# A change to a kernel

A Trainium2 kernel in Tile. Each change is traced through the code before it is run; then its result is given, and at the end why.

## The inputs

From the reference program:

~~~python
D_MODEL = 1024
BATCH = 1
SEQ = 1024
DEPTH = 1
N_MEM = 256
HEAD_DIM = 64
ATTN_WIDTH = D_MODEL // 2
CONV_WIDTH = D_MODEL // 4
XATTN_WIDTH = D_MODEL // 4
N_ATTN_HEADS = ATTN_WIDTH // HEAD_DIM
N_XATTN_HEADS = 4
XATTN_HEAD_DIM = XATTN_WIDTH // N_XATTN_HEADS
MIX_WIDTH = ATTN_WIDTH + CONV_WIDTH + XATTN_WIDTH
IN_PROJ_WIDTH = 3 * ATTN_WIDTH + 3 * CONV_WIDTH + XATTN_WIDTH
DILATED_PATTERNS = ((128, 1), (512, 4), (2048, 16))
CONV_K = 3
D_FF = 4 * D_MODEL
ROPE_THETA = 10000.0
EPS = 1e-6
NEG_INF = -1e30
kernel_name = "hybrid_dilated_attn_shortconv_memxattn_block"
_drawn_inputs = setup_inputs
def setup_inputs(seed: int = 0) -> dict:
    key = jax.random.key(seed)
    ks = jax.random.split(key, 20)
    f32 = jnp.float32
    def w(k, shape, fan_in):
        return jax.random.normal(k, shape, f32) * (fan_in ** -0.5)
    def gain(k, width):
        return 1.0 + 0.05 * jax.random.normal(k, (DEPTH, width), f32)
    x = jax.random.normal(ks[0], (BATCH, SEQ, D_MODEL), f32)
    mem = jax.random.normal(ks[1], (BATCH, N_MEM, D_MODEL), f32)
    offset = jax.random.randint(ks[2], (BATCH, 1), 0, 1024, dtype=jnp.int32)
    positions = offset + jnp.arange(SEQ, dtype=jnp.int32)[None, :]
    return {
        "x": x,
        "mem": mem,
        "positions": positions,
        "g_pre_mix": gain(ks[3], D_MODEL),
        "g_mem": gain(ks[4], D_MODEL),
        "w_in": w(ks[5], (DEPTH, D_MODEL, IN_PROJ_WIDTH), D_MODEL),
        "w_mem_kv": w(ks[6], (DEPTH, D_MODEL, 2 * XATTN_WIDTH), D_MODEL),
        "conv_w": w(ks[7], (DEPTH, CONV_K, CONV_WIDTH), CONV_K),
        "g_attn_out": gain(ks[8], ATTN_WIDTH),
        "g_conv_out": gain(ks[9], CONV_WIDTH),
        "g_xattn_out": gain(ks[10], XATTN_WIDTH),
        "w_out": w(ks[11], (DEPTH, MIX_WIDTH, D_MODEL), MIX_WIDTH),
        "g_post_mix": gain(ks[12], D_MODEL),
        "g_pre_mlp": gain(ks[13], D_MODEL),
        "w_up": w(ks[14], (DEPTH, D_MODEL, D_FF), D_MODEL),
        "w_down": w(ks[15], (DEPTH, D_FF, D_MODEL), D_FF),
        "g_post_mlp": gain(ks[16], D_MODEL),
    }
def setup_inputs(seed=0):
    import zlib
    import numpy as np
    out = dict(_drawn_inputs(seed))
    spreads = {}
    factors = {'g_conv_out': 3.235, 'g_xattn_out': 2.943}
    for name, (base, spread) in spreads.items():
        noise = np.random.default_rng([zlib.crc32(name.encode()), seed]).standard_normal(out[name].shape)
        drawn = base * np.exp(spread * noise) if base else spread * noise
        out[name] = __import__('jax').numpy.asarray(drawn.astype(out[name].dtype))
    for name, factor in factors.items():
        out[name] = (out[name] * factor).astype(out[name].dtype)
    return out
~~~

## The kernel

This version passes the check below. Parts that the changes do not touch are left out, as marked.

~~~python
import math
from contextlib import ExitStack
import numpy as np
import concourse.bass as bass
import concourse.tile as tile
from concourse import mybir
from concourse._compat import with_exitstack
F = mybir.dt.float32
R = mybir.dt.float32r
I = mybir.dt.int32
AF = mybir.ActivationFunctionType
OP = mybir.AluOpType
PE, ACT, DVE, POOL = (getattr(mybir.EngineType, n) for n in ("PE", "Activation", "DVE", "Pool"))
AX = mybir.AxisListType
PSUM = bass.MemoryType.PSUM
DRAM = bass.MemoryType.DRAM
S = 1024
D = 1024
NS = S // 128
KT = D // 128
FF = 4 * D
NM = 256
EPS = 1e-6
BIG = 1e30
TWO_PI = float(np.float32(2.0 * math.pi))
def turns_chunks():
    from fractions import Fraction
    pi = Fraction(31415926535897932384626433832795028841971693993751, 10 ** 49)
    rest = 1 / (2 * pi)
    out = []
    for n in range(5):
        unit = Fraction(1, 2 ** (14 + 12 * n))
        q = rest // unit
        out.append(float(q * unit))
        rest -= q * unit
    return out
@with_exitstack
def hybrid_block(ctx, tc, x, mem, positions, g_pre_mix, g_mem, w_in, w_mem_kv, conv_w, g_attn_out,
# ... lines 39 to 43 left out
    def pool(name, bufs=1, space=None, side="left"):
        kw = {"space": space} if space is not None else {"side": side, "reuse_waits": "tile"}
        return tc.tile_pool(name=name, bufs=bufs, **kw)
# ... lines 47 to 51 left out
    y_d = dram.tile([S, D], F, name="y_d")
    x1_d = dram.tile([S, D], F, name="x1_d")
    def stage(cols=1024, name="stage"):
        return stg.tile([128, cols], F, name=name, tag="stage")
    def bank(tag, bufs, cols=512):
        return ps.tile([128, cols], F, name=tag, tag=tag, bufs=bufs)
    def mm_bank(cols=512):
        return bank("mm", 2, cols)
    def pt_bank():
        return bank("pt", 2)
    def s_bank():
        return bank("sc", 2)
    def ot_bank():
        return bank("ot", 1)
    def tp_bank():
        return bank("tp", 1)
    def copy(o, i, scale=1.0):
        nc.scalar.activation(o, i, AF.Copy, scale=scale)
    def lo_part(lo, src, hi, scale=None):
        if scale is None:
            nc.vector.tensor_sub(lo, src, hi.bitcast(F))
        else:
            nc.vector.scalar_tensor_tensor(lo, src, scale, hi.bitcast(F), op0=OP.mult, op1=OP.subtract)
    def split(hi, lo, src):
        copy(hi, src)
        lo_part(lo, src, hi)
    def mm3(o, a_hi, a_lo, b_hi, b_lo, first, last):
        nc.tensor.matmul(o, a_hi, b_hi, start=first, stop=False)
        nc.tensor.matmul(o, a_hi, b_lo, start=False, stop=False)
        nc.tensor.matmul(o, a_lo, b_hi, start=False, stop=last)
    ident = consts.tile([128, 128], F, name="ident")
    half_neg = consts.tile([128, 1], F, name="half_neg")
    nc.vector.memset(half_neg, -0.5)
    def bcast_load(dst, src_row, n):
        nc.sync.dma_start(dst, bass.AP(tensor=src_row.tensor, offset=src_row.offset, ap=[[0, 128], [1, n]]))
    def gain(src):
        g = gpool.tile([128, 1024], F, name="gain", tag="gain")
        bcast_load(g, src[0], 1024)
        return g
    def rstd(ss, width):
        n = ss.shape[1]
        ms = small.tile([128, n], F, name="ms", tag="ms")
        widths = width if isinstance(width, (list, tuple)) else [width] * n
        i = 0
        while i < n:
            k = i
            while k < n and widths[k] == widths[i]:
                k += 1
            nc.vector.tensor_scalar(ms[:, i:k], ss[:, i:k], 1.0 / widths[i], EPS, op0=OP.mult, op1=OP.add)
            i = k
        r = small.tile([128, n], F, name="rstd", tag="rstd")
        nc.gpsimd.tensor_tensor(r, ms, half_neg.to_broadcast([128, n]), op=OP.pow)
        return r
    def mean_eps(ss, width):
        e = small.tile([128, 1], F, name="mse", tag="mse", bufs=8)
        nc.vector.tensor_scalar(e, ss, 1.0 / width, EPS, op0=OP.mult, op1=OP.add)
        return e
    def rstd2(ss, width, e):
        ms = small.tile([128, 1], F, name="ms", tag="ms")
        nc.vector.tensor_scalar(ms, ss, 1.0 / width, e, op0=OP.mult, op1=OP.add)
        r = small.tile([128, 1], F, name="rstd", tag="rstd")
        nc.gpsimd.tensor_tensor(r, ms, half_neg, op=OP.pow)
        return r
    def sumsq(acc, src, cols):
        sq = junk.tile([128, 1024], mybir.dt.bfloat16, name="sq", tag="sq")
        nc.scalar.activation(sq[:, :cols], src, AF.Square, accum_out=acc)
    def norm_to(o, src, g, r):
        nc.vector.scalar_tensor_tensor(o, src, r, g, op0=OP.mult, op1=OP.mult)
    def transpose_split(src, hi, lo, col, quads=(0, 1), bank=None):
        for q in quads:
            t = (bank or pt_bank)()
            for i in range(4):
                k = 4 * q + i
                nc.tensor.transpose(t[:, i * 128:(i + 1) * 128], src[:, k * 128:(k + 1) * 128], ident)
            v = t.rearrange("p (k s) -> p k s", k=4)
            split(hi[:, 4 * q:4 * q + 4, col:col + 128], lo[:, 4 * q:4 * q + 4, col:col + 128], v)
# ... lines 128 to 131 left out
    hh = ph.tile([128, KT, S], R, name="hh")
    hl = ph.tile([128, KT, S], R, name="hl")
    apool = ExitStack()
    ac = apool.enter_context(pool("aconst", 1))
    kv = apool.enter_context(pool("kv", 1))
    rp = apool.enter_context(pool("rope", 2))
    pp = apool.enter_context(pool("probs", 1))
    order = [7, 6, 5, 4, 3, 2, 1, 0]
    U, L = slice(0, 64), slice(64, 128)
    NSETS, NP, NT = 5, 4, 3
    pos = kv.tile([NS, 128], I, name="pos", tag="QK", bufs=5)
    extra = kv.tile([128, 256], F, name="extra", tag="QK", bufs=5)
    ones, posf = extra[:1, :128], extra[:NS, 128:]
    invf = ac.tile([128, 32], F, name="invf")
    taps = consts.tile([128, 2, 3], F, name="taps")
    first = consts.tile([128, 1], F, name="first")
    nc.scalar.activation(first, half_neg, AF.Square)
    cos = ac.tile([128, NS, 32], F, name="cos")
    sin = ac.tile([128, NS, 32], F, name="sin")
    XT = {}
    tokens = [x[st * 128:(st + 1) * 128] for st in order] + [mem[t * 128:(t + 1) * 128] for t in range(2)]
    def load_x(n):
        XT[n] = stage(name="xt")
        nc.sync.dma_start(XT[n], tokens[n])
    def load_w(src, c0s, width, n_kt, get=None, later=None, engines=None, lows=None, between={}):
        even = len(c0s) == 3 and c0s[2] - c0s[1] == c0s[1] - c0s[0] > 0
        cols = width * len(c0s)
        engines = engines or [nc.gpsimd]
        res = []
        for k0 in range(0, KT, n_kt):
            raw = get() if get else stage(name="wraw")
            rv = raw[:, :n_kt * cols].rearrange("p (k c) -> p k c", k=n_kt)
            if even:
                step = c0s[1] - c0s[0]
                rows = src[k0 * 128:(k0 + n_kt) * 128, :3 * step].rearrange("(k p) (i c) -> p k i c", p=128, i=3)
                for k in range(n_kt):
                    nc.sync.dma_start(rv[:, k].rearrange("p (i c) -> p i c", i=3),
                                      rows[:, k, :, c0s[0]:c0s[0] + width])
                    between.get(k0 + k, lambda: None)()
            for i, c0 in enumerate(c0s if not even else ()):
                nc.sync.dma_start(rv[:, :, i * width:(i + 1) * width],
                                  src[k0 * 128:(k0 + n_kt) * 128, c0:c0 + width].rearrange(
                                      "(k p) c -> p k c", p=128))
            for k in range(n_kt):
                wt = []
                res.append(wt)
                def cut(rv=rv, k=k, wt=wt, eng=engines[(k0 + k) % len(engines)]):
                    wt.append(pw.tile([128, 384], R, name="wh", tag="wh", bufs=8))
                    wt.append(pw.tile([128, 384], R, name="wl", tag="wl", bufs=8))
                    copy(wt[0][:, :cols], rv[:, k])
                    def low():
                        eng.tensor_sub(wt[1][:, :cols], rv[:, k], wt[0][:, :cols].bitcast(F))
                    if lows is None:
                        low()
                    else:
                        lows.append(low)
                if later is None:
                    cut()
                else:
                    later.append(cut)
        return res
    def load_w_in(j, **kw):
        return load_w(w_in, [128 * j, 512 + 128 * j, 1024 + 128 * j], 128, 2, **kw)
    ROUND = 1.5 * 2.0 ** 23
    def tables():
        def part(pool_, name, tag, bufs):
            return pool_.tile([128, NS, 32], F, name=name, tag=tag, bufs=bufs)
        A, A2 = part(pp, "tabA", "YT", 2), part(pp, "tabA2", "YT", 2)
        T, Ff = part(pp, "tabT", "yo", 1), part(pp, "tabF", "tmp", 1)
        A1 = rp.tile([128, NS, 32], R, name="tabA1", tag="ra", bufs=1)
        Ii = rp.tile([128, NS, 32], I, name="tabI", tag="rb", bufs=1)
        pf = ac.tile([128, NS], F, name="pf")
        v = nc.vector
        a1 = A1.bitcast(F)
        c = turns_chunks()
        full = [128, NS, 32]
        yield v.tensor_copy(posf, pos)
        t = s_bank()
        nc.tensor.transpose(t[:, :NS], posf, ident[:NS, :NS])
        yield v.tensor_copy(pf, t[:, :NS])
        yield v.tensor_mul(A, pf[:, :, None].to_broadcast(full), invf[:, None, :].to_broadcast(full))
        yield v.tensor_copy(A1, A)
        yield v.tensor_sub(A2, A, a1)
        yield v.tensor_scalar(T, a1, c[4], None, op0=OP.mult)
        for a, k in ((A2, 3), (a1, 3), (A2, 2)):
            yield v.scalar_tensor_tensor(T, a, c[k], T, op0=OP.mult, op1=OP.add)
        for a, k in ((a1, 2), (A2, 1), (a1, 1), (A2, 0), (a1, 0)):
            yield v.tensor_scalar(Ii, a, c[k], None, op0=OP.mult)
            yield v.scalar_tensor_tensor(Ff, a, c[k], Ii, op0=OP.mult, op1=OP.subtract)
            yield v.tensor_add(T, T, Ff)
        def reduce():
            v = nc.vector
            for o, shift in ((sin, 0.0), (cos, 0.25)):
                if shift:
                    v.tensor_scalar(T, T, shift, None, op0=OP.add)
                v.tensor_scalar(Ff, T, ROUND, ROUND, op0=OP.add, op1=OP.subtract)
                v.tensor_sub(o, T, Ff)
                v.tensor_scalar(o, o, 0.5, -0.5, op0=OP.min, op1=OP.max)
        reduces.append(reduce)
    reduces = []
    mt_h, mt_l = [], []
    def x_sums(n):
        ss = small.tile([128, 1], F, name="ss", tag="ss")
        sumsq(ss, XT[n], 1024)
        RS[n] = rstd(ss, D)
    def x_norm(n):
        norm_to(XT[n], XT[n], g_tok[n // NS], RS[n])
    def x_turn(n, q):
        t = pt_bank()
        for i in range(4):
            k = 4 * q + i
            nc.tensor.transpose(t[:, i * 128:(i + 1) * 128], XT[n][:, k * 128:(k + 1) * 128], ident)
        v = t.rearrange("p (k s) -> p k s", k=4)
        if n < NS:
            cl = slice(order[n] * 128, (order[n] + 1) * 128)
            split(hh[:, 4 * q:4 * q + 4, cl], hl[:, 4 * q:4 * q + 4, cl], v)
        else:
            if n == NS:
                mt_h.append(pp.tile([128, 4, 256], R, name="mth", tag="P", bufs=NP))
                mt_l.append(pp.tile([128, 4, 256], R, name="mtl", tag="P", bufs=NP))
            cl = slice((n - NS) * 128, (n - NS + 1) * 128)
            split(mt_h[q][:, :, cl], mt_l[q][:, :, cl], v)
    RS = {}
    XT[0] = stage(name="xt")
    for q in range(2):
        nc.sync.dma_start(XT[0][:, q * 512:(q + 1) * 512], tokens[0][:, q * 512:(q + 1) * 512])
    row = kv.tile([128, S], F, name="g_row", tag="QK", bufs=NSETS)
    nc.sync.dma_start(row[:1], g_pre_mix)
    nc.vector.memset(ones, 1.0)
    g_tok = {0: ac.tile([128, S], F, name="g_pre", tag="bias")}
    def load_gain(n, dst, src):
        g_tok[n] = dst
        bcast_load(dst, src[0], 1024)
    def small_loads():
        nc.sync.dma_start(pos, positions[0].rearrange("(t p) -> t p", p=128))
        nc.sync.dma_start(invf, bass.AP(tensor=invf_in.tensor, offset=invf_in.offset, ap=[[0, 128], [1, 32]]))
    cuts, lows = [], []
    wj = load_w_in(0, get=lambda: pp.tile([128, 1024], F, name="P", tag="P", bufs=NP), later=cuts, lows=lows,
                   engines=[nc.vector, nc.gpsimd],
                   between={0: lambda: nc.sync.dma_start(ident, ident_in), 4: lambda: load_x(1), 7: small_loads})
    QT, VT = {}, {}
    def rope(p, st, eng=None, where=None):
        eng = eng or nc.vector
        qk = p[:, :256].rearrange("p (a b) -> p a b", b=32)
        wa, wb = where or ((rp, "ra"), (rp, "rb"))
        A, B = (t.tile([128, 8, 32], F, name=tag, tag=tag, bufs=1) for t, tag in (wa, wb))
        eng.tensor_mul(A, qk, cos[:, st, None, :].to_broadcast([128, 8, 32]))
        eng.tensor_mul(B, qk, sin[:, st, None, :].to_broadcast([128, 8, 32]))
        q = rp.tile([128, 2, 128], F, name="qk", tag="qk", bufs=3)
        av = A.rearrange("p (a h) b -> p a h b", h=2)
        bv = B.rearrange("p (a h) b -> p a h b", h=2)
        qv = q.rearrange("p t (a h b) -> p (t a) h b", h=2, b=32)
        eng.tensor_sub(qv[:, :, 0], av[:, :, 0], bv[:, :, 1])
        eng.tensor_add(qv[:, :, 1], av[:, :, 1], bv[:, :, 0])
        return q
    def proj_steps(j, c, w):
        V, q, banks = [], {}, {}
        def mms(i, k0, k1):
            st = 2 * c + i
            if k0 == 0:
                banks[i] = mm_bank()
                if not V:
                    V.append(kv.tile([128, 2, 2, 128], R, name="V", tag="V", bufs=NSETS))
                    VT[j, c] = V[0]
            p = banks[i]
            for k in range(k0, k1):
                a, b = hh[:, k, st * 128:(st + 1) * 128], hl[:, k, st * 128:(st + 1) * 128]
                mm3(p[:, :384], a, b, w[k][0], w[k][1], k == 0, k == KT - 1)
            if k1 == KT:
                q[i] = rope(p, st)
                v = p[:, 256:384].rearrange("p (h e) -> p h e", h=2)
                split(V[0][:, i, :, 0:64], V[0][:, i, :, 64:128], v)
        def turn():
            tp = tp_bank()
            for t in range(2):
                for i in range(2):
                    nc.tensor.transpose(tp[:, t * 256 + i * 128:t * 256 + (i + 1) * 128], q[i][:, t], ident)
            QT[j, c] = qk_parts(tp)
        steps = []
        cost = 2 * 3 * 160
        if c < 0:
            for k0 in range(0, KT, 2):
                for i in (1, 0):
                    steps.append((cost, lambda i=i, k0=k0: mms(i, k0, k0 + 2)))
        else:
            for i in (1, 0):
                for k0 in range(0, KT, 2):
                    steps.append((cost, lambda i=i, k0=k0: mms(i, k0, k0 + 2)))
        return steps, (4 * 107, turn)
    def run(steps):
        for _, f in steps:
            f()
    def with_cuts(steps, cuts):
        cut = [(0, lambda a=a: [f() for f in a]) for a in [cuts[k:k + 2] for k in range(0, KT, 2)]]
        res = cut[:1]
        for n, step in enumerate(steps):
            res += cut[n + 1:n + 2] + [step]
        return res
    def ahead(f, *args):
        with tc.high_priority(10):
            f(*args)
    def weave(main, fill):
        tm, tf = sum(c for c, _ in main), sum(c for c, _ in fill)
        dm = df = 0.0
        n = 0
        for c, f in main:
            while n < len(fill) and df * tm <= dm * tf:
                fill[n][1]()
                df += fill[n][0]
                n += 1
            f()
            dm += c
        run(fill[n:])
    def hi_lo(T, t):
        copy(T[U, 0], t[U])
        copy(T[L, 1], t[L])
        lo_part(T[L, 0], t[U], T[U, 0])
        lo_part(T[U, 1], t[L], T[L, 1])
    def qk_parts(t, copy=copy):
        T = kv.tile([128, 2, 2, 256], R, name="QK", tag="QK", bufs=NSETS)
        hi_lo(T, t.rearrange("p (n c) -> p n c", n=2))
        K = kv.tile([128, 2, 256], R, name="KS", tag="KS", bufs=NSETS)
        copy(K[U], T[L, :, 1].bitcast(F))
        copy(K[L], T[U, :, 1].bitcast(F))
        return T, K
    def scores(o, q, k, ks):
        nc.tensor.matmul(o, q, k, start=True, stop=False)
        nc.tensor.matmul(o, q, ks, start=False, stop=True)
    def pt_parts(t, n):
        th = pp.tile([128, 512], R, name="th", tag="th", bufs=NT)
        tl = pp.tile([128, 512], R, name="tl", tag="tl", bufs=NT)
        split(th[:, :n], tl[:, :n], t[:, :n])
        return th, tl
    def combine(YT, ot, h):
        a, b = (slice(0, 64), slice(64, 128)) if h == 0 else (slice(64, 128), slice(0, 64))
        tmp = pp.tile([128, 256], F, name="tmp", tag="tmp", bufs=1)
        copy(tmp[a], ot[b, h * 256:(h + 1) * 256])
        nc.vector.tensor_add(YT[a], ot[a, h * 256:(h + 1) * 256], tmp[a])
    def y_store(YT, den, c, e0):
        rd = small.tile([128, 4], F, name="rd", tag="rd")
        nc.vector.reciprocal(rd, den)
        tp = tp_bank()
        for i in range(2):
            nc.tensor.transpose(tp[:, i * 128:(i + 1) * 128], YT[:, i * 128:(i + 1) * 128], ident)
        yo = pp.tile([128, 256], F, name="yo", tag="yo", bufs=1)
        nc.vector.tensor_mul(yo.rearrange("p (a b) -> p a b", b=64),
                             tp[:, :256].rearrange("p (a b) -> p a b", b=64),
                             rd[:, :, None].to_broadcast([128, 4, 64]))
        nc.sync.dma_start(y_d[c * 256:(c + 1) * 256, e0:e0 + 128].rearrange("(i p) e -> p i e", p=128),
                          yo.rearrange("p (i e) -> p i e", i=2))
    def head_steps(j, c, h, shared):
        P = [None, None]
        def qk(i):
            qb = 2 * c + i
            nk = (qb + 1) * 128
            if "den" not in shared:
                shared["den"] = small.tile([128, 4], F, name="den", tag="den")
            den = shared["den"]
            p = pp.tile([128, 1024], F, name="P", tag="P", bufs=NP)
# ... lines 391 to 393 left out
            for b0 in range(0, nk, 512):
                s = s_bank()
                n = min(512, nk - b0)
                for k0 in range(0, n, 256):
                    T, K = QT[j, (b0 + k0) // 256]
# ... lines 399 to 401 left out
                m = small.tile([128, 1], F, name="m", tag="m")
                nc.vector.tensor_tensor_reduce(out=p[:, b0:b0 + n], in0=s[:, :n], in1=bias[:, off + b0:off + b0 + n],
                                               op0=OP.add, op1=OP.min, scale=-0.125, scalar=mi, accum_out=m)
            nc.scalar.activation(p[:, :nk], p[:, :nk], AF.Exp, scale=-1.0, bias=m,
                                 accum_out=den[:, 2 * i + h:2 * i + h + 1])
            P[i] = p
        parts = {}
        def turn(kp):
            t = pt_bank()
            blocks = [(0, 0), (0, 1), (1, 0), (1, 1)] if kp < c else [(0, 0), (0, 1), (1, 1)]
            for n, (kb, i) in enumerate(blocks):
                col = (2 * kp + kb) * 128
                nc.tensor.transpose(t[:, n * 128:(n + 1) * 128], P[i][:, col:col + 128], ident)
            parts[kp] = pt_parts(t, 128 * len(blocks))
        def pv(kp):
            if kp == 0 and h == 0:
                shared["ot"] = ot_bank()
                shared["YT"] = pp.tile([128, 256], F, name="YT", tag="YT", bufs=2)
            o = shared["ot"][:, h * 256:(h + 1) * 256]
            V = VT[j, kp]
            for n, b in enumerate(parts[kp]):
                nc.tensor.matmul(o, V[:, 0, h], b[:, 0:256], start=(kp == 0 and n == 0), stop=False,
                                 skip_group_check=True)
            for n, b in enumerate(parts[kp]):
                if kp == c:
                    nc.tensor.matmul(o[:, 128:256], V[:, 1, h], b[:, 256:384], start=False, stop=(n == 1),
                                     skip_group_check=True)
                else:
                    nc.tensor.matmul(o, V[:, 1, h], b[:, 256:512], start=False, stop=False,
                                     skip_group_check=True)
            if kp == c:
                combine(shared["YT"], shared["ot"], h)
        A = [(220 * (c + 1), lambda i=i: ahead(qk, i)) for i in range(2)]
        B = []
        for kp in range(c + 1 + 2):
            if kp <= c:
                B.append((428 if kp < c else 321, lambda kp=kp: turn(kp)))
            if kp >= 2:
                B.append((428, lambda kp=kp: pv(kp - 2)))
        return A, B
    def spread(B, A):
        n = len(B)
        return B[:1] + A[:1] + B[1:(n + 1) // 2] + A[1:] + B[(n + 1) // 2:] if n > 1 else A + B
    RAW, W = {}, {}
    def raw_mms(n, k0):
        st = order[n]
        c, i = divmod(st, 2)
        if k0 == 0:
            W[n] = mm_bank()
            if i:
                VT[0, c] = kv.tile([128, 2, 2, 128], R, name="V", tag="V", bufs=NSETS)
                RAW[c] = pp.tile([128, 2, 256], F, name="qkraw", tag="th" if c % 2 else "tl", bufs=NT)
        p = W[n]
        for k in range(k0, k0 + 2):
            a, b = hh[:, k, st * 128:(st + 1) * 128], hl[:, k, st * 128:(st + 1) * 128]
            mm3(p[:, :384], a, b, wj[k][0], wj[k][1], k == 0, k == KT - 1)
        if k0 + 2 == KT:
            copy(RAW[c][:, i], p[:, :256])
            v = p[:, 256:384].rearrange("p (h e) -> p h e", h=2)
            split(VT[0, c][:, i, :, 0:64], VT[0, c][:, i, :, 64:128], v)
    RQ = {}
    def rope0(n):
        c, i = divmod(order[n], 2)
        if i:
            RQ[c, i] = rope(RAW[c][:, i], order[n])
        else:
            RQ[c, i] = rope(RAW[c][:, i], order[n], nc.gpsimd, ((pp, "yo"), (pp, "tmp")))
    def turn0(c):
        tp = s_bank()
        for t in range(2):
            for i in range(2):
                nc.tensor.transpose(tp[:, t * 256 + i * 128:t * 256 + (i + 1) * 128], RQ[c, i][:, t], ident)
        QT[0, c] = qk_parts(tp)
    def table_steps(n):
        for _ in range(n):
            next(tab, None)
    with tc.manual_schedule(engines={ACT, DVE, POOL, PE}):
        ss = small.tile([128, 2], F, name="ss2", tag="ss2")
        for q in range(2):
            sumsq(ss[:, q:q + 1], XT[0][:, q * 512:(q + 1) * 512], 512)
        s1 = small.tile([128, 1], F, name="s1", tag="s1")
        nc.vector.tensor_add(s1, ss[:, 0:1], ss[:, 1:2])
        r = rstd(s1, D)
        tab = tables()
        for q in range(2):
            cl = slice(q * 512, (q + 1) * 512)
            b = s_bank()
            nc.tensor.matmul(b, ones, row[:1, cl], start=True, stop=True)
            copy(g_tok[0][:, cl], b)
            norm_to(XT[0][:, cl], XT[0][:, cl], g_tok[0][:, cl], r)
        def cut(n=1):
            for _ in range(n):
                cuts.pop(0)()
        def low(n=1):
            for _ in range(n):
                lows.pop(0)()
        cut(2)
        low(2)
        x_turn(0, 0)
        cut()
        low()
        x_turn(0, 1)
        cut()
        low()
        raw_mms(0, 0)
        cut(2)
        low(2)
        raw_mms(0, 2)
        cut()
        x_sums(1)
        low()
        cut()
        low()
        load_x(2)
        load_x(3)
        load_x(4)
        table_steps(3)
        x_norm(1)
        raw_mms(0, 4)
        x_turn(1, 0)
        x_sums(2)
        table_steps(2)
        raw_mms(0, 6)
        x_turn(1, 1)
        x_norm(2)
        x_sums(3)
        for n in range(1, NS):
            if n + 4 < NS + 2:
                load_x(n + 4)
            if n == 4:
                load_gain(1, kv.tile([128, S], F, name="g_mem", tag="QK", bufs=NSETS), g_mem)
            if n == 6:
                cuts = []
                wm = load_w(w_mem_kv, [0], 256, 4, later=cuts, engines=[nc.gpsimd, nc.gpsimd, nc.gpsimd, nc.vector])
            raw_mms(n, 0)
            x_turn(n + 1, 0)
            table_steps(2)
            if n == 5:
                for o in (sin, cos):
                    nc.scalar.activation(o, o, AF.Sin, scale=TWO_PI)
            raw_mms(n, 2)
            x_turn(n + 1, 1)
            if n + 2 < NS + 2:
                x_norm(n + 2)
            if n == 4:
                reduces[0]()
            table_steps(2)
            raw_mms(n, 4)
            if n + 3 < NS + 2:
                x_sums(n + 3)
            table_steps(2)
            for m in {5: (0, 1), 6: (2, 3), 7: (4, 5)}.get(n, ()):
                rope0(m)
            raw_mms(n, 6)
            if n >= 6:
                turn0(9 - n)
        for f in cuts[:2]:
            f()
        bias = ac.tile([128, S], F, name="bias", tag="bias")
        nc.sync.dma_start(bias, bias_in)
        x_turn(NS + 1, 0)
        for f in cuts[2:4]:
            f()
        x_turn(NS + 1, 1)
        rope0(6)
        rope0(7)
        for f in cuts[4:]:
            f()
        turn0(1)
        cuts = []
        wv = load_w(w_mem_kv, [256], 256, 4, later=cuts)
        turn0(0)
    with tc.manual_schedule(engines={ACT, DVE, POOL}):
        KM, VM = [], []
        b = [mm_bank() for _ in range(2)]
        for k in range(KT):
            for pr in range(2):
                c0 = pr * 128
                mm3(b[pr][:, :256], wm[k][0][:, c0:c0 + 128], wm[k][1][:, c0:c0 + 128], mt_h[k // 4][:, k % 4],
                    mt_l[k // 4][:, k % 4], k == 0, k == KT - 1)
            cuts[k]()
        bv = [pt_bank() for _ in range(2)]
        for k in range(KT):
            for t in range(2):
                mm3(bv[t][:, :256], mt_h[k // 4][:, k % 4, t * 128:(t + 1) * 128],
                    mt_l[k // 4][:, k % 4, t * 128:(t + 1) * 128], wv[k][0][:, :256], wv[k][1][:, :256],
                    k == 0, k == KT - 1)
        for pr in range(2):
            T = kv.tile([128, 2, 1, 256], R, name="KM", tag="KM", bufs=2)
            hi_lo(T, b[pr][:, None, :256])
            K = kv.tile([128, 2, 256], R, name="KMS", tag="KMS", bufs=2)
            copy(K[U], T[L, :, 0].bitcast(F))
            copy(K[L], T[U, :, 0].bitcast(F))
            KM.append((T, K))
        for t in range(2):
            vm = kv.tile([128, 4, 128], R, name="VM", tag="VM", bufs=2)
            split(vm[:, :, 0:64], vm[:, :, 64:128], bv[t][:, :256].rearrange("p (h e) -> p h e", h=4))
            VM.append(vm)
    late = []
    def pair_windows(j):
        tasks = [(c, h) for c in (3, 2, 1, 0) for h in range(2)]
        shared = {c: {} for c in range(4)}
        ab = [head_steps(j, c, h, shared[c]) for c, h in tasks]
        out = {c: [] for c in range(4)}
        out[3] += ab[0][0]
        for n, (c, h) in enumerate(tasks):
            nxt = ab[n + 1][0] if n + 1 < len(tasks) else []
            st = spread(ab[n][1], nxt)
            if late:
                st = st[:2] + [late.pop()] + st[2:]
            out[c] += st
            if h == 1:
                late.append((214, lambda c=c: y_store(shared[c]["YT"], shared[c]["den"], c, j * 128)))
        return out
    for j in range(3):
        cuts = []
        wj = load_w_in(j + 1, later=cuts)
        win = pair_windows(j)
        turns = []
        for c in (3, 2, 1, 0):
            steps, turn = proj_steps(j + 1, c, wj)
            if c == 3:
                steps = with_cuts(steps, cuts)
            weave(win[c], steps[:5] + turns + steps[5:])
            turns = [turn]
        run(turns)
    def proj_t(w, c0, half):
        b = mm_bank()
        for k in range(KT):
            mm3(b, w[k][0][:, c0:c0 + 128], w[k][1][:, c0:c0 + 128], hh[:, k, half * 512:(half + 1) * 512],
                hl[:, k, half * 512:(half + 1) * 512], k == 0, k == KT - 1)
        return b
    def proj_t_steps(w, c0, half, done):
        bank_ = []
        def f(k0):
            if k0 == 0:
                bank_.append(mm_bank())
            b = bank_[0]
            for k in range(k0, k0 + 2):
                mm3(b, w[k][0][:, c0:c0 + 128], w[k][1][:, c0:c0 + 128], hh[:, k, half * 512:(half + 1) * 512],
                    hl[:, k, half * 512:(half + 1) * 512], k == 0, k == KT - 1)
            if k0 + 2 == KT:
                done(b)
        return [(6 * 216, lambda k0=k0: f(k0)) for k0 in range(0, KT, 2)]
    QX = {}
    def qx_done(pr, half):
        def f(b):
            T = kv.tile([128, 2, 2, 256], R, name="QK", tag="QK", bufs=NSETS)
            hi_lo(T, b.rearrange("p (n c) -> p n c", n=2))
            for i in range(2):
                QX[2 * half + i, pr] = T[:, :, i]
        return f
    def xattn_steps(c):
        P = [None, None]
        den = {}
        def qk(i):
            if not den:
                for pr in range(2):
                    den[pr] = small.tile([128, 4], F, name=f"den{pr}", tag="den")
            p = pp.tile([128, 1024], F, name="P", tag="P", bufs=NP)
            for pr in range(2):
                s = s_bank()
                T, K = KM[pr]
                for h in range(2):
                    scores(s[:, h * 256:(h + 1) * 256], QX[c, pr][:, h, i * 128:(i + 1) * 128], T[:, h, 0], K[:, h])
                m = small.tile([128, 2], F, name="m2", tag="m2")
                nc.vector.tensor_reduce(m, s.rearrange("p (h k) -> p h k", h=2), axis=AX.X, op=OP.max)
                nc.vector.tensor_scalar(m, m, -0.125, None, op0=OP.mult)
                for h in range(2):
                    cl = slice((2 * pr + h) * 256, (2 * pr + h + 1) * 256)
# ... lines 672 to 675 left out
        def turn(hd):
            t = pt_bank()
            for kb in range(2):
                for i in range(2):
                    n = 2 * kb + i
                    nc.tensor.transpose(t[:, n * 128:(n + 1) * 128],
                                        P[i][:, hd * 256 + kb * 128:hd * 256 + (kb + 1) * 128], ident)
            parts[hd] = pt_parts(t, 512)
        def pv(hd):
            pr, h = divmod(hd, 2)
            if h == 0:
                ot[pr] = ot_bank()
                YT[pr] = pp.tile([128, 256], F, name="YT", tag="YT", bufs=2)
            o = ot[pr][:, h * 256:(h + 1) * 256]
            for kb in range(2):
                for n, b in enumerate(parts[hd]):
                    nc.tensor.matmul(o, VM[kb][:, hd], b[:, kb * 256:(kb + 1) * 256],
                                     start=(kb == 0 and n == 0), stop=(kb == 1 and n == 1))
            combine(YT[pr], ot[pr], h)
        A = [(856, lambda i=i: qk(i)) for i in range(2)]
        B = [(428, lambda: turn(0))]
# ... lines 697 to 705 left out
    def conv_parts(i):
        z, yc = {}, {}
        def c_done(half):
            def f(b):
                if not z:
                    z[0] = stage(name="z")
                copy(z[0][:, half * 512:(half + 1) * 512], b)
            return f
        def start():
            if not yc:
                yc[0] = stage(name="yc")
        def u_done(half):
            def f(b):
                start()
                y, zz = yc[0], z[0]
                s0, s1 = half * 512, (half + 1) * 512
                nc.vector.tensor_mul(zz[:, s0:s1], b, zz[:, s0:s1])
                nc.vector.tensor_scalar(y[:, s0:s1], zz[:, s0:s1], taps[:, i, 2:3], None, op0=OP.mult)
                for d in (1, 2):
                    a = max(s0, d)
                    nc.vector.scalar_tensor_tensor(y[:, a:s1], zz[:, a - d:s1 - d], taps[:, i, 2 - d:3 - d],
                                                   y[:, a:s1], op0=OP.mult, op1=OP.add)
            return f
        def b_done(half):
            def f(b):
                cl = slice(half * 512, (half + 1) * 512)
                nc.vector.tensor_mul(yc[0][:, cl], b, yc[0][:, cl])
            return f
        def turn(half):
            b = tp_bank()
            for n in range(4):
                nc.tensor.transpose(b[:, n * 128:(n + 1) * 128],
                                    yc[0][:, half * 512 + n * 128:half * 512 + (n + 1) * 128], ident)
            o = stage(512, name="yco")
            copy(o, b)
            nc.sync.dma_start(
                y_d[half * 512:(half + 1) * 512, 512 + i * 128:512 + (i + 1) * 128].rearrange(
                    "(t p) e -> p t e", p=128), o.rearrange("p (t e) -> p t e", t=4))
# ... lines 744 to 746 left out
    def both(w, c0, done):
        return proj_t_steps(w, c0, 0, done(0)) + proj_t_steps(w, c0, 1, done(1))
# ... lines 749 to 758 left out
    for n in range(4):
        nxt = xa[n + 1][0] if n < 3 else []
        B = spread(xa[n][1], nxt if n != 1 else [])
        if late:
            B = B[:2] + [late.pop()] + B[2:]
# ... lines 764 to 776 left out
    g_y = gpool.tile([128, 1024], F, name="gy", tag="gain")
# ... lines 778 to 780 left out
    YS, YP, OB, XR = {}, {}, {}, {}
    def xr_load(st):
        XR[st] = stage(name="xr")
        nc.sync.dma_start(XR[st], x[st * 128:(st + 1) * 128])
    def y_norm(st, groups=((0, 512), (512, 256), (768, 256)), get=None):
# ... lines 786 to 793 left out
        ss = small.tile([128, n], F, name="ssy", tag=f"ssy{n}")
# ... lines 795 to 806 left out
    oh = po.tile([128, KT, D], R, name="oh")
    ol = po.tile([128, KT, D], R, name="ol")
    lows = []
    def wo_load(k):
        raw = stage(name="woraw")
        nc.sync.dma_start(raw, w_out[k * 128:(k + 1) * 128])
        copy(oh[:, k], raw)
        lows.append(lambda: lo_part(ol[:, k], raw, oh[:, k]))
    def wo_low():
        if lows:
            lows.pop(0)()
            if WO:
                wo_load(WO.pop(0))
    WO = list(range(KT))
    for _ in range(2):
        wo_load(WO.pop(0))
    g_pm = gx.tile([128, 1024], F, name="g_pm")
    bcast_load(g_pm, g_pre_mlp[0], 1024)
    g_po = gx.tile([128, 1024], F, name="g_po")
    bcast_load(g_po, g_post_mix[0], 1024)
    def y_turn(st, k0, k1):
        if k0 == 0:
            YP[st] = (yt.tile([128, KT, 128], R, name="yh", tag="yh"), yt.tile([128, KT, 128], R, name="yl", tag="yl"))
        y, (yh, yl) = YS[st], YP[st]
        t = pt_bank()
        for k in range(k0, k1):
            nc.tensor.transpose(t[:, (k - k0) * 128:(k - k0 + 1) * 128], y[:, k * 128:(k + 1) * 128], ident)
        split(yh[:, k0:k1], yl[:, k0:k1], t[:, :(k1 - k0) * 128].rearrange("p (k s) -> p k s", s=128))
    YO = {}
    def y_mm(st, part):
        if part == 0:
            YO[st] = [f() for f in ([pt_bank] if st == NS - 1 else [s_bank, mm_bank][st % 2:][:1]) * 2]
        yh, yl = YP[st]
        h, ks = ((0, (0, 1)), (0, (2, 3)), (1, (0, 1)), (1, (2, 3)), (0, (6, 7)), (1, (6, 7)), (0, (4, 5)),
                 (1, (4, 5)))[part]
        for k in ks:
            mm3(YO[st][h], yh[:, k], yl[:, k], oh[:, k, h * 512:(h + 1) * 512], ol[:, k, h * 512:(h + 1) * 512],
                k == 0, k == 5)
# ... lines 845 to 849 left out
        for n, (_, f) in enumerate(tail):
# ... lines 851 to 862 left out
    QB = {(0, 0): "b11", (0, 1): "b21", (1, 0): "b12", (1, 1): "b22"}
    up_pool = ExitStack()
    p2 = up_pool.enter_context(pool("h2T", 1, side="right"))
    TM = {}
    for n in ("b11", "b21", "b22"):
        TM[n] = [p2.tile([128, 4, 512], R, name=n + s, tag=n + s) for s in "hl"]
# ... lines 869 to 872 left out
    RB = {n: (pr4 if n == "b21" else pr).tile([128, 4, 512], F, name="raw_" + n, tag="raw_" + n)
          for n in ("b21", "b11", "b22", "b12")}
    v, g = nc.vector, nc.gpsimd
    def y_tile():
        return yb.tile([128, 1024], F, name="yb", tag="yb")
    def y_post_sums(st):
        o = YO[st]
        ss = small.tile([128, 2], F, name="ss2", tag="ss2")
        ob = OB[st] = stage(name="ob")
        for h in range(2):
            sumsq(ss[:, h:h + 1], o[h], 512)
        v.tensor_mul(ob[:, :512], o[0], g_po[:, :512])
        e = mean_eps(ss[:, 0:1], D)
        yield
        r = rstd2(ss[:, 1:2], D, e)
        v.tensor_mul(ob[:, 512:], o[1], g_po[:, 512:])
        yield r
    def y_post_add(st, r):
        xr, ob = XR[st], OB[st]
        s2 = small.tile([128, 2], F, name="s1b", tag="s1b")
        for h in range(2):
            cl = slice(h * 512, (h + 1) * 512)
            v.scalar_tensor_tensor(xr[:, cl], ob[:, cl], r, xr[:, cl], op0=OP.mult, op1=OP.add)
            sumsq(s2[:, h:h + 1], xr[:, cl], 512)
        nc.sync.dma_start(x1_d[st * 128:(st + 1) * 128], xr)
        return s2
    def y_post_norm(st, s2):
        r = rstd2(s2[:, 1:2], D, mean_eps(s2[:, 0:1], D))
        for h in range(2):
            cl = slice(h * 512, (h + 1) * 512)
            norm_to(OB[st][:, cl], XR[st][:, cl], g_pm[:, cl], r)
    def h2_turn(st, q):
        t = (ot_bank, tp_bank)[q]()
        for i in range(4):
            k = 4 * q + i
            nc.tensor.transpose(t[:, i * 128:(i + 1) * 128], OB[st][:, k * 128:(k + 1) * 128], ident)
        w = t.rearrange("p (k s) -> p k s", k=4)
        n, cl = QB[st // 4, q], slice(st % 4 * 128, st % 4 * 128 + 128)
        copy(RB[n][:, :, cl], w)
        if n in TM:
            split(TM[n][0][:, :, cl], TM[n][1][:, :, cl], w)
    def t_sums(i):
        cl = slice(i * 128, i * 128 + 128)
        b11, b12, b21, b22 = (RB[n][:, :, cl] for n in ("b11", "b12", "b21", "b22"))
        yield v.tensor_sub(b11, b12, b11)
        yield v.tensor_sub(b12, b22, b12)
        yield v.tensor_sub(b22, b22, b11)
        yield v.tensor_sub(b21, b21, b22)
    T_OF = {"t1": "b11", "t2": "b22", "t3": "b12", "t4": "b21"}
    def t_hi(n, c0=0, c1=512):
        copy(TM[n][0][:, :, c0:c1], RB[T_OF[n]][:, :, c0:c1])
    def t_lo(n, c0=0, c1=512):
        lo_part(TM[n][1][:, :, c0:c1], RB[T_OF[n]][:, :, c0:c1], TM[n][0][:, :, c0:c1])
    y_norm(0, ((512, 256),))
    y_norm(1, get=y_tile)
    WR = {}
    def w_raw(ff, get=None):
        raw = get() if get else stage(name="wuraw")
        rv = raw.rearrange("p (k c) -> p k c", k=KT)
        nc.sync.dma_start(rv, w_up[:, ff * 128:(ff + 1) * 128].rearrange("(k p) c -> p k c", p=128))
        WR[ff] = rv
    NPAIR = FF // 256
    AFORMS = {1: "a11", 2: "a12", 3: "s4", 4: "a22", 5: "s1", 6: "s2", 7: "s3"}
    f_d = [{n: dram.tile([1024, 512], F, name=f"f_{n}_{c}") for n in AFORMS.values()} for c in range(2)]
    FORMS = {1: ("a11", "b11"), 2: ("a12", "b21"), 3: ("s4", "b22"), 4: ("a22", "t4"), 5: ("s1", "t1"),
# ... lines 938 to 941 left out
    SX, SY, WO_, PB, EF, AR = {}, {}, {}, {}, {}, {}
    SP = mybir.EngineType.SP
    def w_op(i):
        free = w_high if i < 5 and w_high else w_low
        slot = free.pop(0)
        w = slot[0].tile([128, 2, 4, 128], R, name="wop", tag=slot[1]) if isinstance(slot[1], str) else \
            slot[0][:, slot[1]]
        return (free, slot), w
    def e_tile():
        slot = e_free.pop(0)
        return slot, slot[0].tile([128, 512], F, name="ef", tag=slot[1]) if isinstance(slot[1], str) else \
            slot[0][:, slot[1]]
    def a_block(p, n):
        w = WR[2 * p + (n[1] == "2")]
        return w[:, 0:4] if n[2] == "1" else w[:, 4:8]
    def w_sum(p, i):
        a11, a12, a21, a22 = (a_block(p, n) for n in ("a11", "a12", "a21", "a22"))
        if i == 1:
            SX[p] = ps_.tile([128, 4, 128], F, name="sx", tag=f"sx{p % 2}")
            v.tensor_add(SX[p], a21, a22)
        elif i == 2:
            SY[p] = ps_.tile([128, 4, 128], F, name="sy", tag=f"sy{p % 2}")
            v.tensor_sub(SY[p], SX[p], a11)
        elif i == 3:
            v.tensor_sub(SX[p], a11, a21)
        elif i == 4:
            v.tensor_sub(SY[p], a12, SY[p])
    S_OF = {"s1": SX, "s2": SY, "s3": SX, "s4": SY}
    def w_src(p, i):
        n = FORMS[i][0]
        return S_OF[n][p] if n[0] == "s" else a_block(p, n)
    def w_hi(p, i):
        WO_[p, i] = w_op(i)
        copy(WO_[p, i][1][:, 0], w_src(p, i))
    def w_lo(p, i):
        w = WO_[p, i][1]
        lo_part(w[:, 1], w_src(p, i), w[:, 0])
    def prep(p, i):
        for n in {6: (1, 2), 5: (4,), 7: (3,)}.get(i, ()):
            w_sum(p, n)
        w_hi(p, i)
        w_lo(p, i)
    def f_out(p, n, t):
        c, r = p // 8, p % 8 * 128
        nc.sync.dma_start(f_d[c][n][r:r + 128], t)
    def relu2(t, src=None):
        nc.scalar.activation(t, t if src is None else src, AF.Relu)
        nc.scalar.activation(t, t, AF.Square)
    CHAIN = {6: 1, 7: 1, 4: 1, 3: 5}
    def product(p, i):
# ... lines 992 to 998 left out
        else:
            b = PB[p, i] = (pt_bank if i == 2 else tp_bank if p % 2 else ot_bank)()
        for k in range(4):
            nc.tensor.matmul(b, w[:, 0, k], th[:, k], start=(k == 0 and not prev), stop=False, skip_group_check=True)
            nc.tensor.matmul(b, w[:, 0, k], tl[:, k], start=False, stop=False, skip_group_check=True)
            nc.tensor.matmul(b, w[:, 1, k], th[:, k], start=False, stop=(k == 3), skip_group_check=True)
        slot[0].append(slot[1])
    def product_out(p, i):
# ... lines 1007 to 1024 left out
            def forms():
                e[0] = e_tile()
                a11, a21, a22, s1 = e[1][1], e[6][1], e[5][1], e[0][1]
                v.tensor_add(s1, a21, a22)
                v.tensor_sub(a21, a11, a21)
                v.tensor_sub(a22, s1, a11)
                f_out(p, "s1", s1)
                f_out(p, "s3", a21)
                f_out(p, "s2", a22)
# ... lines 1034 to 1039 left out
            def last():
                v.tensor_sub(e[1][1], t, e[5][1])
                f_out(p, "s4", e[1][1])
                e_free.extend(e[n][0] for n in (0, 6, 5, 4, 1))
# ... lines 1044 to 1073 left out
    ORDER = (1, 5, 6, 3, 7, 2, 4)
    NCH, NSUB = 2, 4
    steps = [(c, i, s) for c in range(NCH) for i in ORDER for s in range(NSUB)]
    a_todo = list(steps)
    def a_load():
        c, i, s = a_todo.pop(0)
        t = AR[c, i, s] = stage(name="fraw").rearrange("p (k s) -> p k s", k=2)
        nc.sync.dma_start(t, f_d[c][AFORMS[i]][s * 256:s * 256 + 256].rearrange("(k p) s -> p k s", p=128))
    def load_next():
        if loads:
            w_raw(loads.pop(0))
        else:
            a_load()
    with tc.manual_schedule(engines={PE, ACT, DVE, POOL, SP}):
# ... lines 1088 to 1104 left out
        for n in ("t2", "t1", "t3"):
            TM[n] = [pt_.tile([128, 4, 512], R, name=n + s, tag=n + s) for s in "hl"]
# ... lines 1107 to 1168 left out
        e2 = gx.tile([128, 2, 512], F, name="ef", tag="g_po")
        e3 = gpool.tile([128, 2, 512], F, name="ef", tag="gain")
        e1 = gx.tile([128, 2, 512], F, name="ef", tag="g_pm")
# ... lines 1172 to 1178 left out
        TM["t4"] = [pt4.tile([128, 4, 512], R, name="t4" + s, tag="t4" + s) for s in "hl"]
# ... lines 1180 to 1182 left out
    OPS, RT = {}, {}
    AT = {1: "b11", 5: "b11", 6: "b11", 3: "b22", 7: "b12", 2: "b21", 4: "b12"}
    SUMS = {5: ("b11", "b12", "b11"), 6: ("b11", "b22", "b11"), 7: ("b12", "b22", "b12")}
    WD = {"b11": (p2, "b11"), "b12": (p2, "b21"), "b22": (p2, "b22")}
    o_free = [(pt_, n + s) for n in ("t2", "t1", "t3") for s in "hl"] + [(yt, None)] * 2
    def b_load(c, n, s):
        if (n, s) not in RT:
            pl, tag = WD[n]
            t = pl.tile([128, 2, 2, 512], F, name="r_" + n, tag=tag + "hl"[s // 2])
            RT[n, s], RT[n, s + 1] = t[:, 0], t[:, 1]
        i, k = int(n[1]), int(n[2])
        r = (c * 8 + 2 * s) * 256
        src = w_down[r:r + 512, (k - 1) * 512:k * 512].rearrange("(k t p) s -> t p k s", t=2, p=128)[i - 1]
        nc.sync.dma_start(RT[n, s], src)
    def op_slot():
        slot = o_free.pop(0)
        if slot[1]:
            t = slot[0].tile([128, 2, 2, 512], R, name="op", tag=slot[1])
            return slot, t[:, 0], t[:, 1]
        return (slot,) + tuple(yt.tile([128, 2, 512], R, name="op", tag=n) for n in ("yh", "yl"))
    def prep2(c, i, s):
        if i in SUMS:
            o, x, y = SUMS[i]
            v.tensor_sub(RT[o, s], RT[x, s], RT[y, s])
        res = []
        for raw in (AR.pop((c, i, s)), RT[AT[i], s]):
            slot, hi, lo = op_slot()
            split(hi, lo, raw)
            res.append((slot, hi, lo))
        OPS[c, i, s] = res
        if i == 2:
            v.tensor_sub(RT["b12", s], RT["b21", s], RT["b11", s])
# ... lines 1215 to 1217 left out
    with tc.manual_schedule(engines={PE, ACT, DVE, SP}):
        for n, x in enumerate(seq):
            if n == 3:
                t_hi("t4")
                t_lo("t4")
                w4 = pr4.tile([128, 2, 2, 4, 128], R, name="wop", tag="raw_b21")
# ... lines 1224 to 1255 left out
    C = {q: pa.tile([128, 4, 512], F, name=f"c{q}", tag=f"c{q}") for q in (11, 22, 12)}
    C[21] = pr4.tile([128, 4, 512], F, name="c21", tag="raw_b21")
    g_po2 = gain(g_post_mlp)
    BANKS = {}
    def set_banks(c, i):
        fs = [(pt_bank, pt_bank, ot_bank, tp_bank), (mm_bank, mm_bank, s_bank, s_bank)][(i in (5, 3, 2)) != (c % 2)]
        BANKS[c, i] = [f() for f in fs]
    def sub_mm(c, i, s, sts):
        (_, ah, al), (_, bh, bl) = OPS[c, i, s]
# ... lines 1265 to 1270 left out
        for st in sts:
            b = BANKS[c, CHAIN.get(i, i)][st]
            cl = slice(st * 128, st * 128 + 128)
            for k in range(2):
                for m, (x, y) in enumerate(((ah, bh), (ah, bl), (al, bh))):
                    nc.tensor.matmul(b, x[:, k, cl], y[:, k], start=(fresh and s == 0 and k == 0 and m == 0),
                                     stop=(s == NSUB - 1 and k == 1 and m == 2), skip_group_check=True)
    XL, SS, SE = {}, {}, {}
    def x_load(t, get=stage, **kw):
        XL[t] = get(name="x1r") if get is stage else get([128, 1024], F, name="x1r", **kw)
        nc.sync.dma_start(XL[t], x1_d[t * 128:(t + 1) * 128])
    def piece(t, h, src, to):
        if t not in SS:
            SS[t] = small.tile([128, 2], F, name="ssl", tag=f"ssl{t}", bufs=1)
        sumsq(SS[t][:, h:h + 1], src, 512)
        if h:
            SE[t] = mean_eps(SS[t][:, 1:2], D)
        r = None if h else rstd2(SS[t][:, 0:1], D, SE.pop(t))
        v.tensor_mul(to, src, g_po2[:, h * 512:(h + 1) * 512])
        return r
    def finish(t, srcs, r):
        for h in range(2):
            cl = slice(h * 512, (h + 1) * 512)
            v.scalar_tensor_tensor(XL[t][:, cl], srcs[h], r, XL[t][:, cl], op0=OP.mult, op1=OP.add)
            nc.sync.dma_start(out[t * 128:(t + 1) * 128, cl], XL[t][:, cl])
    QUAD = {1: 11, 2: 11, 6: 12, 3: 12, 5: 22, 7: 22, 4: 21}
# ... lines 1297 to 1312 left out
    NEXT = {7: ("b22",), 2: ("b11", "b21"), 4: ("b12",)}
# ... lines 1314 to 1353 left out
_INS = ["x", "mem", "positions", "g_pre_mix", "g_mem", "w_in", "w_mem_kv", "conv_w", "g_attn_out", "g_conv_out",
        "g_xattn_out", "w_out", "g_post_mix", "g_pre_mlp", "w_up", "w_down", "g_post_mlp"]
def constants():
    ident = np.eye(128, dtype=np.float32)
    p = np.arange(128)[:, None]
    delta = p - np.arange(S)[None, :] + 7 * 128
    c = ((delta >= 0) & (delta <= 128)).astype(np.int64)
    c += (delta >= 0) & (delta <= 512) & (delta % 4 == 0)
    c += (delta >= 0) & (delta % 16 == 0)
    bias = np.where(c > 0, 8.0 * np.log(np.maximum(c, 1).astype(np.float64)), -BIG).astype(np.float32)
    invf = (10000.0 ** -(np.arange(32, dtype=np.float64) * 2.0 / 64.0)).astype(np.float32)
    return {"ident": ident, "bias": bias, "invf": invf}
def kernel(**inputs):
# ... lines 1367 to 1371 left out
    args = [nc.dram_tensor(f"in_{n}", a.shape, mybir.dt.from_np(a.dtype), kind="ExternalInput").ap()
            for n, a in arrays.items()]
    o = nc.dram_tensor("out_0", (1, S, D), F, kind="ExternalOutput").ap()
# ... lines 1375 to 1379 left out
~~~

## The check

Each version is built for the chip and then run in the instruction-level simulator with its race detector on. The run must end, and the outputs must be finite and agree with the reference within bounds. A version can fail by a data race, a semaphore race, a deadlock, NaN or inf, wrong values, a read of memory that it has not written, or a refusal by the build. The simulator fills memory that was never written with NaN and refuses most reads of bytes that still belong to an earlier tile. Tile gives a tile its slot at its first write; tiles of one tag take their slots in the order in which the code first writes them, while other ready work may be reordered; a deadlock over slots is found when the kernel is built. The race detector takes semaphore waits and drains, with what follows from them, as order. Queue order serves between TensorE's matmuls and transposes, except in the row-tile case below; on another engine it does not order a compute instruction's write after an earlier compute instruction's read, whatever the distance. It also counts as data races, when nothing orders them, two engines on one PSUM bank and 32-partition quadrant, reads included; two matmuls from different row tiles of one tiling mode into one bank and quadrant; and two Pool instructions in which different Q7 cores both read or both write the same 16 partitions, the cores being counted from each operand's start partition. A wait on an engine's compute instruction covers its earlier compute instructions. Most reads of SBUF or PSUM bytes last written under another tensor's name are refused, padding included.

## Change 1, to the kernel above

~~~diff
--- before.py
+++ after.py
@@ -252,6 +252,14 @@
             cl = slice((n - NS) * 128, (n - NS + 1) * 128)
             split(mt_h[q][:, :, cl], mt_l[q][:, :, cl], v)
     RS = {}
+    zero = kv.tile([128, 384], F, name="zero", tag="V", bufs=NSETS)
+    zr = kv.tile([128, 384], R, name="zr", tag="V", bufs=NSETS)
+    nc.vector.memset(zero, 0.0)
+    nc.vector.tensor_copy(zr, zero)
+    def keep(src, n):
+        b = ot_bank()
+        for _ in range(n):
+            nc.tensor.matmul(b[:, :384], src[:, :128], src[:, :384], start=True, stop=True)
     XT[0] = stage(name="xt")
     for q in range(2):
         nc.sync.dma_start(XT[0][:, q * 512:(q + 1) * 512], tokens[0][:, q * 512:(q + 1) * 512])
@@ -483,6 +491,7 @@
         nc.vector.tensor_add(s1, ss[:, 0:1], ss[:, 1:2])
         r = rstd(s1, D)
         tab = tables()
+        keep(zr, 8)
         for q in range(2):
             cl = slice(q * 512, (q + 1) * 512)
             b = s_bank()
@@ -534,6 +543,8 @@
                 cuts = []
                 wm = load_w(w_mem_kv, [0], 256, 4, later=cuts, engines=[nc.gpsimd, nc.gpsimd, nc.gpsimd, nc.vector])
             raw_mms(n, 0)
+            if n == 1:
+                keep(wj[KT - 1][0], 9)
             x_turn(n + 1, 0)
             table_steps(2)
             if n == 5:
@@ -559,6 +570,7 @@
             f()
         bias = ac.tile([128, S], F, name="bias", tag="bias")
         nc.sync.dma_start(bias, bias_in)
+        keep(hh[:, 0], 9)
         x_turn(NS + 1, 0)
         for f in cuts[2:4]:
             f()
@@ -568,6 +580,7 @@
         for f in cuts[4:]:
             f()
         turn0(1)
+        keep(hh[:, 0], 13)
         cuts = []
         wv = load_w(w_mem_kv, [256], 256, 4, later=cuts)
         turn0(0)
~~~

### Trace

1. The hunks, in order.
 - After `RS = {}`: `zero` [128,384] F and `zr` [128,384] R, both in pool `kv` under tag "V" with `bufs=NSETS` (5). A DVE memset and a DVE copy write them. A function `keep(src, n)` takes one `ot_bank()` and issues n matmuls into its columns 0:384.
 - After `tab = tables()`: `keep(zr, 8)` on TensorE.
 - In the loop, after `raw_mms(n, 0)`: `keep(wj[KT - 1][0], 9)` for n == 1, reading a "wh" tile.
 - After the `bias` load: `keep(hh[:, 0], 9)`.
 - After `turn0(1)`: `keep(hh[:, 0], 13)`.

2. Shapes and space. A V tile [128,2,2,128] is 512 × 4 = 2048 bytes per partition; `zero` and `zr` are 384 × 4 = 1536. The slot takes the larger size, so SBUF does not grow. In PSUM the tags are mm 2, pt 2, sc 2, ot 1, tp 1, which is 8 banks. `keep` uses the existing ot bank, and its 384 fp32 columns are 1536 bytes of 2048.

3. Operand legality in `keep`. `nc.tensor.matmul(b[:, :384], src[:, :128], src[:, :384], start=True, stop=True)` has a stationary operand of 128 partitions × 128 columns and a moving operand of 128 × 384, giving 128 × 384 in fp32. Both inputs are R in SBUF and the output is PSUM, the only place TensorE writes. The two inputs overlap, but both are only read. For `hh` [128,8,1024], `hh[:, 0]` is [128,1024], so the slices 0:128 and 0:384 are inside it, and dim 0 is still the partition. `zr` is made by a DVE copy from F to R, which gives values written as R; `hh` and `wt[0]` come from an ACT copy into R tiles.

4. Who writes `zr` before its first read? `nc.vector.memset(zero, 0.0)` writes all 384 columns and `nc.vector.tensor_copy(zr, zero)` reads exactly those and writes all 384 of `zr`. Tile tracks both dependencies, DVE to DVE and DVE to TensorE, with semaphores. The products are 0 × 0, so no NaN can come from here.

5. Is `wj[KT - 1][0]` filled at n == 1? `later=cuts` makes eight `cut` closures, each appending the hi tile first by `wt.append`. The calls before the loop are `cut(2)`, `cut()`, `cut()`, `cut(2)`, `cut()`, `cut()`: 2+1+1+2+1+1 = 8. Hence `wj[7]` has its pair, and index 0 is the hi tile. `copy(wt[0][:, :cols], rv[:, k])` has cols = 3 × 128 = 384, all that `keep` reads. The tile stays in use through `raw_mms(7, 6)`, so the new reader does not extend its life, and the later "wh" tiles for `wm` still come after it.

6. Are columns 0:384 of `hh[:, 0]` written when read? They belong to st 0, 1 and 2. `order` is 7 down to 0, so these are tokens n = 7, 6, 5. `x_turn(n + 1, 0)` runs for token 5 at loop n = 4, token 6 at n = 5 and token 7 at n = 6. Quad 0 writes k = 0..3, including k = 0. At n = 7 the loop turns token 8, which goes to `mt_h`. Both calls on `hh` come after the loop, and the dependency on the ACT copy is tracked. No later printed line writes `hh`, so there is no write after these reads apart from pool reuse, which waits on the tile's accessors.

7. Could the "V" slots run out and lock? First writes in that tag are `zero`, `zr`, VT[0,3], VT[0,2], VT[0,1]: five slots. VT[0,0] is the sixth, at `raw_mms(6, ...)` since order[6] = 1 is odd. It needs `zero` free; the last accessor of `zero` is the DVE copy at the start, which waits on nothing later. VT[1,3] is the seventh and needs `zr` free, whose last accessor is the eighth matmul of `keep(zr, 8)`, far earlier in TensorE order. From VT[1,2] on, the need is as before: VT[0,3] is used only in window c = 3, because `pv` takes kp ≤ c. No cycle forms.

8. Does the new occupant of those slots race with the old readers? VT[0,0] is first written by ACT's `copy` inside `split`, which waits for the release of `zero`. The DVE `lo_part` reads that hi value, so it is behind the ACT copy and hence behind the old DVE read. The same chain holds for `zr`, with TensorE as the old reader. Stale bytes are not read either: `split` fills 0:64 and 64:128 for both heads and for i = 1 and i = 0, all 2048 bytes, before `pv` reads `V[:, 0, h]` and `V[:, 1, h]`.

9. The ot bank with bufs=1: do four `keep` tiles in succession hang? No instruction reads any of them, so each is released by its own matmuls. The next user is TensorE again, in the same queue order as written. The Trainium skill's PSUM page says matmuls start and complete in program order, so these overwrites land in order. All use 128 contraction rows, so different row tiles do not meet in this bank. The one-row `ones` matmul goes to an sc bank.

10. Does leftover content in ot spoil the first real use? `pv` at kp = 0, n = 0 uses `start=True` over 256 columns and all 128 partitions; the PSUM page of the Trainium skill says that clears the bank's written bits. Head 1 does the same in columns 256:512 after head 0's last matmul has been issued. `combine` reads only the half written for its head. Each `keep` matmul has start and stop both true, so no group is left open.

11. Bank conflicts: in the prologue `x_turn` uses pt, `raw_mms` mm, and `turn0` and the tables sc. ACT and DVE do not touch ot there, so no two engines meet in that bank.

12. Placement under the manual schedules. `keep(zr, 8)` comes before the gain matmuls and waits only on DVE work issued before the block. The call at n == 1 waits on ACT copies already passed; those on `hh` wait on copies from earlier trips. None waits on an instruction placed after it. The left-out parts of `head_steps` cannot be checked; its `pv` and `combine` are printed.

13. Weighing. No fault has been found: the added matmuls produce results that nothing reads and serve only to occupy TensorE. The riskiest new access is the reuse of the "V" slots by VT[0,0] and VT[1,3], closed by the early last accesses of `zero` and `zr` and by `split` writing hi on ACT before lo on DVE. The forecast is that the version builds, runs to the end and gives the same outputs.

Verdict before the run: it passes the check (chance of passing: 93 in 100).

### Result

The version passed the check. It also gave the right result on a Trainium2 chip.

## Why change 1 passed

A near version read memory that it had not written, or went out of bounds:

~~~text
RuntimeError: Attempt to read data for sbuf tensor hh_83 (id: 8) accessed memory that's uninitialized
~~~

From that version to this one:

~~~diff
--- before.py
+++ after.py
@@ -545,5 +545,5 @@
             raw_mms(n, 0)
             if n == 1:
-                keep(hh[:, 0, 512:], 9)
+                keep(wj[KT - 1][0], 9)
             x_turn(n + 1, 0)
             table_steps(2)
~~~

The weakest point is the operand of the call at n == 1. `keep` reads columns 0:128 and 0:384 of whatever it is given, so all 384 must already be written there.

In this version the operand is `wj[KT - 1][0]`, the eighth hi tile. Before the loop, `cut` calls run 2+1+1+2+1+1 = 8 closures. The last of them executes `copy(wt[0][:, :cols], rv[:, k])` with cols = 384, so every column read exists.

The near version gave `keep` the slice `hh[:, 0, 512:]`. Its stationary operand is `hh` columns 512:640 and its moving operand 512:896, which are sequence tiles 4, 5 and 6. `order` is 7, 6, 5, ..., so by then only tokens 0 and 1, tiles 7 and 6, had been turned. Tile 5 is token 2, turned by `x_turn(n + 1, 0)` on the line after `keep`; tile 4 is token 3, one trip later. The message names `hh_83` as uninitialized; it gives no columns, but tiles 4 and 5 are the unwritten ones among those read.

The deciding rule comes from the check's refusal of unwritten reads, seen in the message; the columns come from the code. The `zero` and `zr` tiles in tag "V" cause no hold-up, because their last readers come early.

The trace in hindsight. The forecast was right. Step 5 decided it: it counted eight `cut` closures run before the loop and 384 written columns per hi tile, and written columns are exactly what the near version's operand lacked. Step 7's slot count also stands: `zero`, `zr`, VT[0,3], VT[0,2], VT[0,1] take five, VT[0,0] is sixth and VT[1,3] seventh.

The result settles the doubt in step 12 about the left-out lines of `head_steps`, since the version built, ran to its end and matched, on a chip as well. Step 13 ranked the "V" slot reuse as the riskiest access; the near run shows the operand of the n == 1 call was the easier one to get wrong.

To carry over. When a filler matmul is added inside a loop that fills a buffer in descending tile order, list the columns both operands read and check that the turns already issued wrote every one of them.
